# A change to a kernel

A Trainium2 kernel in raw Bass for eight cores. Each change is traced through the code before it is run; then its result is given, and at the end why.

## The reference

~~~python
import math
import jax, jax.numpy as jnp
from jax import lax
import numpy as np
D_MODEL = 1024
BATCH = 8
SEQ = 2048
DEPTH = 2
F32 = jnp.float32
EPS = 1e-6
N_SUB = 3
D_FF = ((8 * D_MODEL // 3 + 127) // 128) * 128
FFN_RES_WEIGHT = 0.5
D_MIX = D_MODEL
POOL_WINDOWS = (2, 4, 8, 16)
N_POOL = len(POOL_WINDOWS)
POOL_WIDTH = D_MIX // 2
POOL_GD = POOL_WIDTH // N_POOL
SGU_WIDTH = D_MIX // 2
SGU_HEADS = 4
SGU_HD = SGU_WIDTH // SGU_HEADS
CHUNK = 128
SSM_WIDTH = D_MIX
SSM_GROUP = 16
SSM_GROUPS = SSM_WIDTH // SSM_GROUP
SSM_STATE = 64
DT_MIN = 1e-3
DT_MAX = 1e-1
N_EVEN = (DEPTH + 1) // 2
N_ODD = DEPTH // 2
kernel_name = 'hybrid_pool_sgu_s5_macaron_adaln'
def rmsnorm(x, g):
    xf = x.astype(F32)
    y = xf * lax.rsqrt(jnp.mean(xf * xf, axis=-1, keepdims=True) + EPS)
    return (y * g.astype(F32)).astype(x.dtype)
def sublayer(x, fn, mod_k, g_pre, g_post, res_weight):
    shift, scale, gate = mod_k[:, 0, None, :], mod_k[:, 1, None, :], mod_k[:, 2, None, :]
    h = rmsnorm(x, g_pre) * (1.0 + scale) + shift
    y = rmsnorm(fn(h), g_post)
    return x + res_weight * gate * y
def swiglu(h, w_in, w_out):
    a, b = jnp.split(h @ w_in, 2, axis=-1)
    return (jax.nn.silu(a) * b) @ w_out
def pool_mixer(a, w_group, ch_scale):
    s_len = a.shape[1]
    cs = jnp.cumsum(a.astype(F32), axis=1)
    pos = jnp.arange(1, s_len + 1, dtype=F32)[None, :, None]
    diffs = []
    for g, w in enumerate(POOL_WINDOWS):
        sl = slice(g * POOL_GD, (g + 1) * POOL_GD)
        c_g = cs[..., sl]
        lagged = jnp.pad(c_g, ((0, 0), (w, 0), (0, 0)))[:, :s_len]
        mean = (c_g - lagged) / jnp.minimum(pos, float(w))
        diffs.append(mean - a[..., sl].astype(F32))
    d = jnp.stack(diffs, axis=2).astype(a.dtype)
    y = jnp.einsum('bsgi,gio->bsgo', d, w_group)
    return y.reshape(a.shape) * ch_scale
def sgu_mixer(z, ln_g, ln_b, w_s, b_s):
    u, v = jnp.split(z, 2, axis=-1)
    bsz, s_len, _ = u.shape
    vf = v.astype(F32).reshape(bsz, s_len, SGU_HEADS, SGU_HD)
    mu = jnp.mean(vf, axis=-1, keepdims=True)
    var = jnp.mean(jnp.square(vf - mu), axis=-1, keepdims=True)
    vn = ((vf - mu) * lax.rsqrt(var + EPS)).reshape(bsz, s_len, SGU_WIDTH) * ln_g + ln_b
    vn = vn.astype(u.dtype).reshape(bsz, s_len // CHUNK, CHUNK, SGU_HEADS, SGU_HD)
    causal = jnp.tril(jnp.ones((CHUNK, CHUNK), dtype=bool))
    w = jnp.where(causal[None], w_s, 0.0)
    s = jnp.einsum('hts,bcshd->bcthd', w, vn) + b_s.T[None, None, :, :, None]
    return u * s.reshape(bsz, s_len, SGU_WIDTH)
def s5_mixer(u, lam_re, lam_im, b_re, b_im, c_re, c_im, d_skip, log_dt, w_glu):
    bsz, s_len, _ = u.shape
    lam = lax.complex(lam_re.astype(F32), lam_im.astype(F32))
    dt = jnp.exp(log_dt.astype(F32))[:, None]
    lam_bar = jnp.exp(lam * dt)
    bmat = lax.complex(b_re.astype(F32), b_im.astype(F32))
    b_bar = ((lam_bar - 1.0) / lam)[..., None] * bmat
    cmat = lax.complex(c_re.astype(F32), c_im.astype(F32))
    uf = u.astype(F32)
    ug = uf.reshape(bsz, s_len, SSM_GROUPS, SSM_GROUP).astype(jnp.complex64)
    bu = jnp.einsum('gpn,bsgn->bsgp', b_bar, ug)
    a_seq = jnp.broadcast_to(lam_bar, (1, s_len) + lam_bar.shape)
    def combine(left, right):
        a_l, x_l = left
        a_r, x_r = right
        return a_r * a_l, a_r * x_l + x_r
    _, states = lax.associative_scan(combine, (a_seq, bu), axis=1)
    y = jnp.einsum('gnp,bsgp->bsgn', cmat, states).real.reshape(bsz, s_len, SSM_WIDTH)
    y = y + d_skip.astype(F32) * uf
    g = jax.nn.gelu(y).astype(u.dtype)
    a, b = jnp.split(g @ w_glu, 2, axis=-1)
    return a * jax.nn.sigmoid(b)
def setup_inputs(seed: int = 0) -> dict:
    key = jax.random.key(seed)
    ks = iter(jax.random.split(key, 32))
    def nrm(shape, scale):
        return jax.random.normal(next(ks), shape, F32) * scale
    D = D_MODEL
    x = nrm((BATCH, SEQ, D), 1.0)
    c = nrm((BATCH, D), 1.0)
    ada_w = nrm((DEPTH, D, N_SUB * 3 * D), 0.5 * D ** -0.5)
    ada_b = nrm((DEPTH, N_SUB * 3 * D), 0.02)
    norm_pre = 1.0 + nrm((DEPTH, N_SUB, D), 0.02)
    norm_post = 1.0 + nrm((DEPTH, N_SUB, D), 0.02)
    ffn_w_in = nrm((DEPTH, 2, D, 2 * D_FF), D ** -0.5)
    ffn_w_out = nrm((DEPTH, 2, D_FF, D), D_FF ** -0.5)
    ab_w_in = nrm((N_EVEN, D, POOL_WIDTH + 2 * SGU_WIDTH), D ** -0.5)
    pool_w = nrm((N_EVEN, N_POOL, POOL_GD, POOL_GD), POOL_GD ** -0.5)
    pool_scale = 1.0 + nrm((N_EVEN, POOL_WIDTH), 0.1)
    sgu_ln_g = 1.0 + nrm((N_EVEN, SGU_WIDTH), 0.02)
    sgu_ln_b = nrm((N_EVEN, SGU_WIDTH), 0.02)
    sgu_w = nrm((N_EVEN, SGU_HEADS, CHUNK, CHUNK), 0.5 * CHUNK ** -0.5)
    sgu_b = 1.0 + nrm((N_EVEN, SGU_HEADS, CHUNK), 0.02)
    ab_w_out = nrm((N_EVEN, POOL_WIDTH + SGU_WIDTH, D), (POOL_WIDTH + SGU_WIDTH) ** -0.5)
    ssm_w_in = nrm((N_ODD, D, SSM_WIDTH), D ** -0.5)
    n_idx = jnp.arange(SSM_STATE, dtype=F32)
    ssm_lam_re = -0.5 + nrm((N_ODD, SSM_GROUPS, SSM_STATE), 0.01)
    ssm_lam_im = jnp.pi * n_idx + nrm((N_ODD, SSM_GROUPS, SSM_STATE), 0.01)
    ssm_b_re = nrm((N_ODD, SSM_GROUPS, SSM_STATE, SSM_GROUP), (2 * SSM_GROUP) ** -0.5)
    ssm_b_im = nrm((N_ODD, SSM_GROUPS, SSM_STATE, SSM_GROUP), (2 * SSM_GROUP) ** -0.5)
    ssm_c_re = nrm((N_ODD, SSM_GROUPS, SSM_GROUP, SSM_STATE), SSM_STATE ** -0.5)
    ssm_c_im = nrm((N_ODD, SSM_GROUPS, SSM_GROUP, SSM_STATE), SSM_STATE ** -0.5)
    ssm_d = nrm((N_ODD, SSM_WIDTH), 1.0)
    ssm_log_dt = jax.random.uniform(next(ks), (N_ODD, SSM_GROUPS), F32,
                                    math.log(DT_MIN), math.log(DT_MAX))
    ssm_w_glu = nrm((N_ODD, SSM_WIDTH, 2 * D), SSM_WIDTH ** -0.5)
    return {'x': x, 'c': c, 'ada_w': ada_w, 'ada_b': ada_b,
            'norm_pre': norm_pre, 'norm_post': norm_post,
            'ffn_w_in': ffn_w_in, 'ffn_w_out': ffn_w_out,
            'ab_w_in': ab_w_in, 'pool_w': pool_w, 'pool_scale': pool_scale,
            'sgu_ln_g': sgu_ln_g, 'sgu_ln_b': sgu_ln_b, 'sgu_w': sgu_w, 'sgu_b': sgu_b,
            'ab_w_out': ab_w_out, 'ssm_w_in': ssm_w_in,
            'ssm_lam_re': ssm_lam_re, 'ssm_lam_im': ssm_lam_im,
            'ssm_b_re': ssm_b_re, 'ssm_b_im': ssm_b_im,
            'ssm_c_re': ssm_c_re, 'ssm_c_im': ssm_c_im,
            'ssm_d': ssm_d, 'ssm_log_dt': ssm_log_dt, 'ssm_w_glu': ssm_w_glu}
def reference(x, c, ada_w, ada_b, norm_pre, norm_post, ffn_w_in, ffn_w_out,
              ab_w_in, pool_w, pool_scale, sgu_ln_g, sgu_ln_b, sgu_w, sgu_b, ab_w_out,
              ssm_w_in, ssm_lam_re, ssm_lam_im, ssm_b_re, ssm_b_im, ssm_c_re, ssm_c_im,
              ssm_d, ssm_log_dt, ssm_w_glu):
    cond = jax.nn.silu(c)
    for l in range(DEPTH):
        mod = (cond @ ada_w[l] + ada_b[l]).reshape(-1, N_SUB, 3, D_MODEL)
        i = l // 2
        x = sublayer(x, lambda h: swiglu(h, ffn_w_in[l, 0], ffn_w_out[l, 0]),
                     mod[:, 0], norm_pre[l, 0], norm_post[l, 0], FFN_RES_WEIGHT)
        if l % 2 == 0:
            def mix(h):
                z = h @ ab_w_in[i]
                y_a = pool_mixer(z[..., :POOL_WIDTH], pool_w[i], pool_scale[i])
                y_b = sgu_mixer(jax.nn.gelu(z[..., POOL_WIDTH:]), sgu_ln_g[i], sgu_ln_b[i],
                                sgu_w[i], sgu_b[i])
                return jnp.concatenate([y_a, y_b], axis=-1) @ ab_w_out[i]
        else:
            def mix(h):
                return s5_mixer(h @ ssm_w_in[i], ssm_lam_re[i], ssm_lam_im[i],
                                ssm_b_re[i], ssm_b_im[i], ssm_c_re[i], ssm_c_im[i],
                                ssm_d[i], ssm_log_dt[i], ssm_w_glu[i])
        x = sublayer(x, mix, mod[:, 1], norm_pre[l, 1], norm_post[l, 1], 1.0)
        x = sublayer(x, lambda h: swiglu(h, ffn_w_in[l, 1], ffn_w_out[l, 1]),
                     mod[:, 2], norm_pre[l, 2], norm_post[l, 2], FFN_RES_WEIGHT)
    return x
~~~

## The kernel

This version passes the check below. Parts that the changes do not touch are left out, as marked.

~~~python
import contextlib
import numpy as np
import concourse.bass as bass
import concourse.mybir as mybir
from concourse.bass_utils import run_bass_kernel_spmd
F32 = mybir.dt.float32
BF16 = mybir.dt.bfloat16
AF = mybir.ActivationFunctionType
ALU = mybir.AluOpType
D = 1024
S = 2048
HS = 1024
DFF = 2816
NM = 22
EPS = 1e-6
ENGS = ("pe", "act", "dve", "pool", "sp")
ORDER = [(0, 0, 0.5), (0, 1, 1.0), (0, 2, 0.5), (1, 0, 0.5), (1, 1, 1.0), (1, 2, 0.5)]
GRAN = 256
TABLE_SET = {AF.Silu: "silu", AF.Sin: "silu", AF.Ln: "nle", AF.Exp: "nle", AF.Gelu_apprx_tanh: "gelu", AF.Sigmoid: "sig"}
def heap_push(h, item):
    h.append(item)
    i = len(h) - 1
    while i > 0 and h[i] < h[(i - 1) // 2]:
        j = (i - 1) // 2
        h[i], h[j] = h[j], h[i]
        i = j
# ... lines 27 to 43 left out
    def __init__(self, ap, key, n, space, f32):
        self.ap, self.key, self.n, self.space, self.f32 = ap, key, n, space, f32
class Prog:
    def __init__(self, nc):
        self.nc = nc
        self.ops = []
        self.last_w = {}
        self.readers = {}
        self.chan_last = {}
        self.batch_last = {}
    def granules(self, keys):
        out = []
        for name, lo, hi in keys:
            out.extend((name, g) for g in range(lo // GRAN, (hi + GRAN - 1) // GRAN))
        return out
    def op(self, eng, fn, reads=(), writes=(), chan=None, cost=100.0, cls=1, fset=None, nbytes=0, batch=None, tgt=0.0, after=()):
        i = len(self.ops)
        deps = set(after)
        gw = self.granules(writes)
        gr = self.granules(reads)
        for k in gr:
            w = self.last_w.get(k)
            if w is not None:
                deps.add(w)
        for k in gw:
            w = self.last_w.get(k)
            if w is not None:
                deps.add(w)
            deps.update(self.readers.get(k, ()))
        deps.discard(i)
        if chan is not None:
            for d in list(deps):
                if self.ops[d]["batch"] == (chan, batch):
                    deps.discard(d)
                    deps |= self.ops[d]["deps"]
        o = dict(i=i, eng=eng, fn=fn, deps=deps, order=set(), chan=chan, cost=cost, cls=cls, fset=fset, nbytes=nbytes,
                 sig=False, cnt=None, batch=(chan, batch), tgt=tgt)
        if chan is not None:
            if chan in self.chan_last:
                o["order"].add(self.chan_last[chan])
            self.chan_last[chan] = i
            self.batch_last[(chan, batch)] = i
        self.ops.append(o)
        for k in gr:
            self.readers.setdefault(k, []).append(i)
        for k in gw:
            self.last_w[k] = i
            self.readers[k] = []
        return i
    def finish_batches(self):
        for o in self.ops:
            extra = set()
            for d in o["deps"]:
                p = self.ops[d]
                if p["chan"] is not None and not (o["chan"] == p["chan"] and o["batch"] == p["batch"]):
                    extra.add(self.batch_last[p["batch"]])
            o["deps"] |= extra
            if o["i"] in o["deps"]:
                raise ValueError("a batch waits for itself")
            if any(d > o["i"] for d in o["deps"]):
                raise ValueError("a batch is split by its reader")
    def schedule(self):
        ops = self.ops
# ... lines 107 to 167 left out
    def emit(self, final_wait_eng="sp"):
        nc = self.nc
        ops = [self.ops[i] for i in self.seq]
# ... lines 171 to 178 left out
        waits = {}
        for o in ops:
            e = o["eng"]
            need = {}
            for d in o["deps"]:
                p = self.ops[d]
                if p["chan"] is not None:
                    key = ("chan", p["chan"])
                    need[key] = max(need.get(key, 0), upto[d])
                else:
                    if p["eng"] == "pe" and e == "pe":
                        continue
                    key = ("eng", p["eng"])
# ... lines 192 to 194 left out
            for key, val in need.items():
                rank = val if key[0] == "chan" else pos[val]
                if seen[e].get(key, -1) >= rank:
                    continue
                seen[e][key] = rank
                if key[0] == "eng":
                    self.ops[val]["sig"] = True
                ws.append((key, val))
            waits[o["i"]] = ws
        cnt = {e: 0 for e in ENGS}
        for o in ops:
            if o["chan"] is None and o["sig"]:
                cnt[o["eng"]] += 1
                o["cnt"] = cnt[o["eng"]]
        with contextlib.ExitStack() as st:
            esem = {e: st.enter_context(nc.semaphore("s_" + e)) for e in ENGS}
            csem = {c: st.enter_context(nc.semaphore("c_%d" % i)) for i, c in enumerate(total)}
            block = st.enter_context(nc.Block())
            def make(e):
                def body(eng):
                    for o in ops:
                        if o["eng"] != e:
                            continue
                        for key, val in waits[o["i"]]:
                            if key[0] == "chan":
                                eng.wait_ge(csem[key[1]], val)
                            else:
                                eng.wait_ge(esem[key[1]], self.ops[val]["cnt"])
                        inst = o["fn"](eng)
                        if o["chan"] is not None:
                            inst.then_inc(csem[o["chan"]], 16)
                        elif o["sig"]:
                            inst.then_inc(esem[e], 1)
# ... lines 228 to 233 left out
            block.vector(make("dve"))
            block.gpsimd(make("pool"))
            block.sync(make("sp"))
class Sb:
    def __init__(self, handle, name, nbytes):
        self.name, self.nbytes = name, nbytes
        self.h = {True: handle, False: handle.bitcast(BF16)}
    def view(self, off, dims, f32, p0, np_):
        sz = 4 if f32 else 2
        if off % sz:
            raise ValueError("alignment")
        w = self.nbytes // sz
        e = off // sz
        lo = e + sum(min(0, s * (c - 1)) for s, c in dims)
        hi = e + sum(max(0, s * (c - 1)) for s, c in dims) + 1
# ... lines 249 to 252 left out
        for _, c in dims:
            n *= c
        return View(ap, (self.name, lo * sz, hi * sz), n, "sb", f32)
    def f(self, off, dims, p0=0, np_=128):
        return self.view(off, dims, True, p0, np_)
    def b(self, off, dims, p0=0, np_=128):
        return self.view(off, dims, False, p0, np_)
def build():
    nc = bass.Bass("TRN2", target_bir_lowering=False)
    def din(name, shape):
        return nc.dram_tensor(name, list(shape), F32, kind="ExternalInput").ap()
# ... lines 264 to 268 left out
    d_npost = din("npost_r", [128, 2, 3, 8])
    d_win = din("win_r", [2, 2, NM, 128, 2048])
    d_wout = din("wout_r", [2, 2, 8, 128, NM * 128])
    d_abp = din("abp_r", [2, 128, 2048])
    d_abu = din("abu_r", [2, 128, 2048])
# ... lines 274 to 294 left out
    Ud = [nc.dram_tensor("Ud_scr%d" % p, [1024, 1024], BF16, kind="Internal").ap() for p in range(2)]
    Yd = [nc.dram_tensor("Yd_scr%d" % p, [1024, 1024], BF16, kind="Internal").ap() for p in range(2)]
    Kd = nc.dram_tensor("Kd_scr", [16, 64 * 240], BF16, kind="Internal").ap()
    Bd = nc.dram_tensor("Bd_scr", [128, 8192], BF16, kind="Internal").ap()
    Cd = nc.dram_tensor("Cd_scr", [128, 8192], BF16, kind="Internal").ap()
    Xs = [nc.dram_tensor("Xs_scr%d" % p, [1024, 1024], F32, kind="Internal").ap() for p in range(2)]
    Ad = nc.dram_tensor("Ad_scr", [128, 672], F32, kind="Internal").ap()
    d_out = nc.dram_tensor("outT", [D, S], F32, kind="ExternalOutput").ap()
    st = contextlib.ExitStack()
    with st:
        def sb(name, nbytes):
            return Sb(st.enter_context(nc.sbuf_tensor(name, [128, nbytes // 4], F32)), name, nbytes)
        NRING = 5
        X = sb("xT_sb", 65536)
        U = sb("Ureg", 45056)
        Y = sb("Yreg", 32768)
        H = [sb("HA", 16384), sb("HB", 16384)]
        RING = sb("ring", NRING * 4096)
        SQ = sb("sqt", 2048)
        RS = sb("rstd", 8192)
        COND = sb("cond", 2048)
        CST = sb("consts", 3840)
        ps_t = st.enter_context(nc.psum_tensor("ps", [128, 4096], F32))
        ps_h = {True: ps_t, False: ps_t.bitcast(BF16)}
        def PS(bank, col=0, dims=((1, 512),), f32=True, p0=0, np_=128):
            w = 4096 if f32 else 8192
            per = w // 8
            ap = bass.AP(ps_h[f32], p0 * w + bank * per + col, [[w, np_]] + [list(d) for d in dims])
            n = 1
            for _, c in dims:
                n *= c
            hi = col + sum(s * (c - 1) for s, c in dims)
            return View(ap, ("ps", bank * GRAN, (bank + hi // per + 1) * GRAN), n, "ps", f32)
        P = Prog(nc)
        def keys(*views):
            return [v.key for v in views if isinstance(v, View)]
        def raw(v):
            return v.ap if isinstance(v, View) else v
        def rw(outs, ins):
            r = keys(*ins)
            return r, keys(*outs) + [k for k in r if k[0] == "ps"]
        def mm(o, l, r, start=True, stop=True, cls=0):
            P.op("pe", lambda e: e.matmul(o.ap, l.ap, r.ap, start=start, stop=stop), reads=keys(l, r), writes=keys(o),
                 cost=max(60.0, r.n / 2.4 + 3.0) * (4 if r.f32 else 1), cls=cls)
        def tr(o, i, ident, cls=-1):
            P.op("pe", lambda e: e.transpose(o.ap, i.ap, ident.ap), reads=keys(i, ident), writes=keys(o), cost=120.0, cls=cls)
        def act(o, i, func, bias=0.0, scale=1.0, cls=1):
            r, w = rw([o], [i, bias, scale])
            c = 186.0 + 0.833 * i.n + (93.0 if isinstance(bias, View) else 0) + (93.0 if isinstance(scale, View) else 0)
            P.op("act", lambda e: e.activation(out=o.ap, in_=i.ap, func=func, bias=raw(bias), scale=raw(scale)),
                 reads=r, writes=w, cost=c, cls=cls, fset=TABLE_SET.get(func))
        def tt(o, a, b, op, cls=1):
            r, w = rw([o], [a, b])
            P.op("dve", lambda e: e.tensor_tensor(out=o.ap, in0=a.ap, in1=b.ap, op=op), reads=r, writes=w,
                 cost=(a.n + 151) / 0.96, cls=cls)
        def stt(o, a, s, b, op0, op1, cls=1):
            r, w = rw([o], [a, s, b])
            P.op("dve", lambda e: e.scalar_tensor_tensor(out=o.ap, in0=a.ap, scalar=raw(s), in1=b.ap, op0=op0, op1=op1),
                 reads=r, writes=w, cost=(a.n + 200) / 0.96, cls=cls)
        def ts(o, a, s1, s2, op0, op1=None, cls=1):
            r, w = rw([o], [a, s1, s2])
            if op1 is None:
                fn = lambda e: e.tensor_scalar(out=o.ap, in0=a.ap, scalar1=raw(s1), scalar2=None, op0=op0)
            else:
                fn = lambda e: e.tensor_scalar(out=o.ap, in0=a.ap, scalar1=raw(s1), scalar2=raw(s2), op0=op0, op1=op1)
            P.op("dve", fn, reads=r, writes=w, cost=(a.n / 2 + 151) / 0.96, cls=cls)
        def cp(o, a, cls=1):
            r, w = rw([o], [a])
            P.op("dve", lambda e: e.tensor_copy(out=o.ap, in_=a.ap), reads=r, writes=w, cost=(a.n / 2 + 151) / 0.96, cls=cls)
        def ms(o, val, cls=1):
            P.op("dve", lambda e: e.memset(o.ap, val), writes=keys(o), cost=(o.n + 100) / 0.96, cls=cls)
        def dma(q, o, i, chan, batch, nbytes, reads=(), writes=(), cls=1, tgt=0.0):
            P.op(q, lambda e: e.dma_start(out=raw(o), in_=raw(i)), reads=list(reads) + keys(i), writes=list(writes) + keys(o),
                 chan=chan, batch=batch, cost=530.0 if q == "pool" else 60.0, nbytes=nbytes, cls=cls, tgt=tgt)
        c_off = [0]
        def const(nbytes):
            o = c_off[0]
            c_off[0] += (nbytes + 63) // 64 * 64
            if c_off[0] > CST.nbytes:
                raise ValueError("consts")
            return o
        o_ones, o_ident = const(256), const(256)
        o_adab, o_npre, o_npost = const(576), const(192), const(192)
        o_mod, o_gs, o_coef = const(576), const(192), const(192)
        o_halo = const(256)
        o_inv, o_psc, o_lng, o_lnb = const(64), const(16), const(16), const(16)
        o_bn, o_mv, o_ln = const(192), const(256), const(128)
        o_carry = const(256)
        ones = CST.b(o_ones, [[1, 128]])
        ident = CST.b(o_ident, [[1, 128]])
        modc = lambda s, i, n=1: CST.f(o_mod + (s * 24 + i) * 4, [[1, n]])
        gsc = lambda s, k, n=1: CST.f(o_gs + (s * 8 + k) * 4, [[1, n]])
        coefc = lambda s, k, n=1: CST.f(o_coef + (s * 8 + k) * 4, [[1, n]])
        x_at = lambda k, t, n=512: X.f((t // HS) * 32768 + k * 4096 + (t % HS) * 4, [[1, n]])
        h_at = lambda p, k, t, n=512: H[p].b(k * 2048 + t * 2, [[1, n]])
        y_at = lambda k, nn, n=512, yb=None: (yb or Y).f(k * 4096 + nn * 2048, [[1, n]])
        u_at = lambda m, nn: U.b(m * 2048 + nn * 1024, [[1, 512]])
        ring_n = [0]
        batch_n = [0]
        def bat():
            batch_n[0] += 1
            return batch_n[0]
        def ring_load(src, n, f32=False):
            s = ring_n[0] % NRING
            ring_n[0] += 1
            v = (RING.f if f32 else RING.b)(s * 4096, [[1, n]])
            dma("sp" if f32 else "pool", v, src, ("ring", s, f32), bat(), 128 * n * 4)
            return s
        rb = lambda s, off, n=128: RING.b(s * 4096 + off * 2, [[1, n]])
        ms(ones, 1.0 / 1024.0)
        b0 = bat()
        ctmp = Y.f(28672, [[1, 1024]])
        dma("sp", ctmp, d_c, "cond", b0, 524288)
        for n in range(2):
            b1 = bat()
            for k in range(8):
                dma("sp", x_at(k, n * 512), d_x[k * 128:(k + 1) * 128, n * 512:(n + 1) * 512], "x%d" % n, b1, 262144)
        act(COND.b(0, [[1, 1024]]), ctmp, AF.Silu)
        def mod_tile(s, mt, slot_view):
            l, sub, _ = ORDER[s]
            o = modc(s, mt)
            P.op("dve", lambda e: e.scalar_tensor_tensor(out=slot_view.ap, in0=slot_view.ap, scalar=1.0, in1=COND.b(0, [[1, 1024]]).ap,
                                                         op0=ALU.mult, op1=ALU.mult, accum_out=o.ap),
                 reads=keys(slot_view, COND.b(0, [[1, 1024]])), writes=keys(slot_view, o), cost=1400.0, cls=0)
        def mod_fin(s, which):
            l, sub, rw_ = ORDER[s]
            ab = lambda lo, n: CST.f(o_adab + (l * 72 + sub * 24 + lo) * 4, [[1, n]])
            np_ = lambda o: CST.f(o + (l * 24 + sub * 8) * 4, [[1, 8]])
            if which == 0:
                tt(modc(s, 0, 16), modc(s, 0, 16), ab(0, 16), ALU.add)
                stt(gsc(s, 0, 8), modc(s, 8, 8), 1.0, np_(o_npre), ALU.add, ALU.mult)
            else:
                tt(modc(s, 16, 8), modc(s, 16, 8), ab(16, 8), ALU.add)
                stt(coefc(s, 0, 8), modc(s, 16, 8), float(rw_), np_(o_npost), ALU.mult, ALU.mult)
        for i in range(16):
            mt = (i + 8) % 16
            v = U.f((i % 11) * 4096, [[1, 1024]])
            dma("sp", v, d_ada[0, mt], ("adaU", i % 11), bat(), 524288)
            mod_tile(0, mt, v)
        bs = bat()
        for o_, src, n in ((o_adab, d_adab, 144), (o_npre, d_npre, 48), (o_npost, d_npost, 48), (o_inv, d_invfix, 16),
                           (o_psc, d_pscale, 4), (o_lng, d_lng, 4), (o_lnb, d_lnb, 4)):
            dims = [[72, 2], [1, 72]] if n == 144 else ([[24, 2], [8, 3], [1, 8]] if n == 48 else [[1, n]])
            dma("sp", CST.f(o_, dims), src, "small", bs, 128 * n * 4)
        dma("pool", ident, d_ident, "ident", bat(), 65536)
        mod_fin(0, 0)
        mod_queue = []
# ... lines 442 to 446 left out
        def mod_feed(rate):
            mod_acc[0] += rate
            while mod_queue and (mod_acc[0] >= 1.0 or mod_queue[0][1] in ("a", "b")):
                s_, mt = mod_queue.pop(0)
                if mt == "a":
                    mod_fin(s_, 0)
                elif mt == "b":
                    mod_fin(s_, 1)
                else:
                    l, sub, _ = ORDER[s_]
                    slot = ring_load(d_ada[l, sub * 24 + mt], 1024, f32=True)
                    mod_tile(s_, mt, RING.f(slot * 4096, [[1, 1024]]))
                    mod_acc[0] -= 1.0
        def mod_need(s_, part):
            while (s_, part) in mod_queue:
                mod_acc[0] = max(mod_acc[0], 0.0)
                mod_feed(1.0)
        sq_n = [0]
        def sq_slot():
            sq_n[0] += 1
            return SQ.b((sq_n[0] % 2) * 1024, [[1, 512]])
        def pre_norm(s, p, yb=None):
            mod_need(s, "a")
            for nn in range(2):
                for k in range(8):
                    q = sq_slot()
                    act(q, x_at(k, p * HS + nn * 512), AF.Square)
                    mm(PS(6 + nn), ones, q, start=(k == 0), stop=(k == 7), cls=-1)
            for nn in range(2):
                r = RS.f(4096 + nn * 2048, [[1, 512]])
                act(r, PS(6 + nn), AF.Ln, bias=EPS)
                act(r, r, AF.Exp, scale=-0.5, cls=-2)
            for nn in range(2):
                r = RS.f(4096 + nn * 2048, [[1, 512]])
                for k in range(8):
                    tt(y_at(k, nn, yb=yb), x_at(k, p * HS + nn * 512), r, ALU.mult)
                    act(h_at(p, k, nn * 512), y_at(k, nn, yb=yb), AF.Identity, bias=modc(s, k), scale=gsc(s, k))
        def post_norm(s, p, perm=False, store=False, yb=None, blocks=((0, 512, 0), (512, 512, 1))):
            mod_need(s, "b")
            r2 = {}
            for t, n, bk in blocks:
                r2[t] = RS.f(t * 4, [[1, n]])
                act(r2[t], PS(4 + bk, 0, [[1, n]]), AF.Ln, bias=EPS)
                act(r2[t], r2[t], AF.Exp, scale=-0.5, cls=-2)
            for t, n, bk in blocks:
                for k in range(8):
                    y = (yb or Y).f(k * 4096 + t * 4, [[1, n]])
                    stt(y, y, coefc(s, k), r2[t], ALU.mult, ALU.mult)
                    if perm:
                        xv = X.f(p * 32768 + k * 4096 + t // 128 * 4, [[1, 4], [8, 128]])
                        tt(xv, xv, (yb or Y).f(k * 4096 + t * 4, [[128, 4], [1, 128]]), ALU.add)
                    else:
                        xv = x_at(k, p * HS + t, n)
                        tt(xv, xv, y, ALU.add)
                    if store:
                        dma("sp", d_out[k * 128:(k + 1) * 128, p * HS + t:p * HS + t + n], xv, ("out", p), 0, 512 * n,
                            writes=[("out", (k * 8 + p * 4 + t // 256) * GRAN, (k * 8 + p * 4 + (t + n) // 256) * GRAN)])
        def evac(bank, j, nn):
            act(y_at(j, nn), PS(bank), AF.Copy, cls=0)
            q = sq_slot()
            tt(q, PS(bank), y_at(j, nn), ALU.mult, cls=0)
            mm(PS(4 + nn), ones, q, start=(j == 0), stop=(j == 7), cls=-1)
        def win(s, p, feed, lo=0, hi=NM):
            l, sub, _ = ORDER[s]
            f = 0 if sub == 0 else 1
            for m in range(lo, hi):
                slot = ring_load(d_win[l, f, m], 2048)
                for nn in range(2):
                    pa, pb = nn * 2, nn * 2 + 1
                    for which, bank in ((0, pa), (1, pb)):
                        for k in range(8):
                            mm(PS(bank), rb(slot, k * 256 + which * 128), h_at(p, k, nn * 512), start=(k == 0), stop=(k == 7))
                    act(u_at(m, nn), PS(pa), AF.Silu, cls=0)
                    tt(u_at(m, nn), PS(pb), u_at(m, nn), ALU.mult, cls=0)
                mod_feed(feed)
        def wout(s, p, feed):
            l, sub, _ = ORDER[s]
            f = 0 if sub == 0 else 1
            for j in range(8):
                base = (j % 2) * 2
                for half in range(2):
                    slot = ring_load(d_wout[l, f, j, :, half * 1408:(half + 1) * 1408], 1408)
                    for nn in range(2):
                        for kk in range(11):
                            m = half * 11 + kk
                            mm(PS(base + nn), rb(slot, kk * 128), u_at(m, nn), start=(m == 0), stop=(m == NM - 1))
                for nn in range(2):
                    evac(base + nn, j, nn)
                mod_feed(feed)
        def wout_last(s, p):
            l, sub, _ = ORDER[s]
            f = 0 if sub == 0 else 1
            place = [(H[0], i * 2816) for i in range(5)] + [(X, i * 2816) for i in range(11)]
            for i in range(16):
                buf, off = place[i]
                j, half = i // 2, i % 2
                dma("pool", buf.b(off, [[1, 1408]]), d_wout[l, f, j, :, half * 1408:(half + 1) * 1408], ("wl", i), bat(), 720896)
            cnt = 0
            for t, n, bk in ((0, 512, 0), (512, 256, 1), (768, 256, 2)):
                bk = 4 + bk
                for j in range(8):
                    bank = cnt % 4
                    cnt += 1
                    for m in range(NM):
                        buf, off = place[j * 2 + m // 11]
                        mm(PS(bank, 0, [[1, n]]), buf.b(off + (m % 11) * 256, [[1, 128]]), U.b(m * 2048 + t * 2, [[1, n]]), start=(m == 0), stop=(m == NM - 1))
                    y = Y.f(j * 4096 + t * 4, [[1, n]])
                    act(y, PS(bank, 0, [[1, n]]), AF.Copy, cls=0)
                    sq_n[0] += 1
                    q = SQ.b((sq_n[0] % 2) * 1024, [[1, n]])
                    tt(q, PS(bank, 0, [[1, n]]), y, ALU.mult, cls=0)
                    mm(PS(bk, 0, [[1, n]]), ones, q, start=(j == 0), stop=(j == 7), cls=-1)
                post_norm(s, p, store=True, blocks=((t, n, bk - 4),))
        PI = float(np.pi)
        def s5_setup():
            b1 = bat()
            so = {}
            off = [0]
            def alloc(nm, nbytes):
                so[nm] = off[0]
                off[0] += (nbytes + 255) // 256 * 256
            for nm in ("lamre", "lamim", "dt", "ar", "ai", "mag", "s2", "sn", "cs", "Lr", "Li", "nr", "den", "qr", "qi", "t0", "t1"):
                alloc(nm, 128)
            alloc("pw", 2304)
            alloc("pwr", 2048)
            alloc("A", 2688)
            alloc("bb", 6144 + 128)
            alloc("cre", 2048)
            alloc("cim", 2048)
            alloc("cpr", 2304)
            alloc("cpi", 2304)
            sm = lambda nm: Y.f(so[nm], [[1, 32]])
            for nm, src in (("lamre", d_lamre), ("lamim", d_lamim), ("dt", d_logdt)):
                dma("sp", sm(nm), src, "s5p", b1, 16384)
            for nm, src in (("cre", d_cre), ("cim", d_cim)):
                dma("sp", Y.f(so[nm], [[1, 512]]), src, "s5p", b1, 262144)
            HB = H[1]
            o_bre, o_bim, o_o, o_k, o_t, o_bp, o_cs, o_bs = 0, 2048, 0, 2304, 6144, 8448, 10496, 12544
            o_dd = 28672
            dma("sp", HB.f(o_bre, [[1, 512]]), d_bre, "s5p", b1, 262144)
            dma("sp", HB.f(o_bim, [[1, 512]]), d_bim, "s5p", b1, 262144)
            if off[0] > o_dd:
                raise ValueError("setup %d" % off[0])
            ce = dict(cls=2)
            def t_(o, a, b, op):
                tt(o, a, b, op, **ce)
            act(sm("dt"), sm("dt"), AF.Exp, cls=2)
            t_(sm("ar"), sm("lamre"), sm("dt"), ALU.mult)
            t_(sm("ai"), sm("lamim"), sm("dt"), ALU.mult)
            act(sm("mag"), sm("ar"), AF.Exp, cls=2)
            act(sm("sn"), sm("ai"), AF.Sin, scale=0.125, cls=2)
# ... lines 598 to 607 left out
            t_(sm("den"), sm("den"), sm("t0"), ALU.add)
            P.op("dve", lambda e: e.reciprocal(out=sm("den").ap, in_=sm("den").ap), reads=keys(sm("den")), writes=keys(sm("den")), cost=250.0, cls=2)
            t_(sm("qr"), sm("nr"), sm("lamre"), ALU.mult)
            t_(sm("t0"), sm("Li"), sm("lamim"), ALU.mult)
# ... lines 612 to 617 left out
            def cmul(orr, oi, ar_, ai_, br_, bi_, t, o):
                t_(t, ai_, bi_, ALU.mult)
                t_(o, ar_, br_, ALU.mult)
                t_(orr, o, t, ALU.subtract)
                t_(t, ai_, br_, ALU.mult)
                t_(o, ar_, bi_, ALU.mult)
                t_(oi, o, t, ALU.add)
# ... lines 625 to 649 left out
            for lev in range(7):
                ts(At(lev, 1), At(lev, 2), -1.0, None, ALU.mult, **ce)
                if lev < 6:
# ... lines 653 to 655 left out
                    stt(At(lev + 1, 2), At(lev, 0), 2.0, At(lev, 2), ALU.mult, ALU.mult, **ce)
            dma("sp", Ad, Y.f(so["A"], [[1, 672]]), "s5st", 0, 344064, writes=[("Ad", 0, GRAN)])
            dma("sp", Y.f(o_dd, [[1, 1024]], 0, 16), d_dd, "dd", bat(), 65536)
            for hf in range(2):
                ms(HB.b(o_k + hf * 1920, [[240, 4], [1, 112]], 0, 16), 0.0, **ce)
            for pb in range(8):
# ... lines 662 to 672 left out
                for im, nm, sc in ((0, "cpr", 1.0), (1, "cpi", -1.0)):
                    act(HB.b(o_cs + im * 256, [[256, 4], [1, 128]]), Y.f(so[nm] + 64, [[144, 4], [1, 128]]), AF.Copy, scale=sc, cls=2)
                dma("sp", Cd[:, pb * 1024:(pb + 1) * 1024], HB.b(o_cs, [[1, 1024]]), "s5c", bat(), 262144, writes=[("Cd", pb * GRAN, (pb + 1) * GRAN)])
                for pp in range(4):
                    for im in range(2):
                        tr(PS(7, (pp * 2 + im) * 128, [[1, 128]], f32=False), HB.b(o_bp + im * 1024 + pp * 256, [[1, 128]]), ident)
                act(HB.b(o_bs, [[1, 1024]]), PS(7, 0, [[1, 1024]], f32=False), AF.Copy, cls=2)
                dma("sp", Bd[:, pb * 1024:(pb + 1) * 1024], HB.b(o_bs, [[1, 1024]]), "s5b", bat(), 262144, writes=[("Bd", pb * GRAN, (pb + 1) * GRAN)])
                for pp in range(4):
                    for g2 in range(2):
# ... lines 683 to 689 left out
                for g2 in range(2):
                    ko = o_k + 224 + g2 * 480
                    act(HB.b(ko, [[480, 4], [1, 128]], 0, 16), PS(4 + g2, 0, [[128, 4], [1, 128]], np_=16), AF.Copy, cls=2)
                    tt(HB.b(ko, [[480, 4], [1, 16]], 0, 16), PS(4 + g2, 0, [[128, 4], [1, 16]], np_=16),
                       Y.f(o_dd + pb * 512 + g2 * 64, [[32, 4], [1, 16]], 0, 16), ALU.add, cls=2)
                dma("sp", Kd[:, pb * 1920:(pb + 1) * 1920], HB.b(o_k, [[1, 1920]], 0, 16), "s5k", bat(), 61440, writes=[("Kd", pb * 8 * GRAN, (pb + 1) * 8 * GRAN)])
        UO = 32768
        o_A, o_W0, o_W1, o_d, o_E, o_wm, o_pw = UO, UO + 2304, UO + 4608, UO + 6912, UO + 7936, UO + 9984, UO + 11008
# ... lines 698 to 704 left out
        def mixer0_prep():
            b = bat()
            sg, bs, tri = U.f(16384, [[1, 512]]), U.f(18432, [[1, 512]]), U.f(20480, [[1, 128]])
            dma("sp", sg, d_sguw, "m0", b, 262144)
            dma("sp", bs, d_bsb, "m0", b, 262144)
            dma("sp", tri, d_tri, "m0", b, 65536)
            dma("pool", U.b(o_pw, [[1, 512]]), d_poolw, "poolw", bat(), 262144)
            tt(U.b(o_wm, [[128, 4], [1, 128]]), U.f(16384, [[128, 4], [1, 128]]), U.f(20480, [[0, 4], [1, 128]]), ALU.mult)
            mm(PS(7), ones, U.b(o_wm, [[1, 512]]), cls=-1)
# ... lines 714 to 720 left out
        def vhat(p, tc, hd):
            return (Y.b(16384 + tc * 1024 + hd * 256, [[1, 128]]) if p == 0 else H[0].b(tc * 1024 + hd * 256, [[1, 128]]))
        def abin_v(p):
            slots = [ring_load(d_abv[i], 2048) for i in range(2)]
            for tc in range(8):
# ... lines 726 to 729 left out
                for hd in range(4):
                    v = Y.f(tc * 2048 + hd * 512, [[1, 128]])
                    bn = CST.f(o_bn + (tc % 2) * 96 + hd * 24, [[1, 6]])
                    mv = CST.f(o_mv + (tc * 4 + hd) * 8, [[1, 2]])
                    P.op("dve", lambda e, v=v, bn=bn: e.bn_stats(out=bn.ap, in_=v.ap), reads=keys(v), writes=keys(bn), cost=250.0)
                    P.op("dve", lambda e, mv=mv, bn=bn: e.bn_aggr(out=mv.ap, in_=bn.ap), reads=keys(bn), writes=keys(mv), cost=120.0)
            rs = CST.f(o_ln, [[1, 32]])
            act(rs, CST.f(o_mv + 4, [[2, 32]]), AF.Ln, bias=EPS)
            act(rs, rs, AF.Exp, scale=-0.5, cls=-2)
            for tc in range(8):
                for hd in range(4):
                    i = tc * 4 + hd
                    ts(vhat(p, tc, hd), Y.f(tc * 2048 + hd * 512, [[1, 128]]), CST.f(o_mv + i * 8, [[1, 1]]), CST.f(o_ln + i * 4, [[1, 1]]),
                       ALU.subtract, ALU.mult)
        def pool(p):
            slot = None
            for g in range(4):
# ... lines 747 to 772 left out
        def abin_u(p):
            for g in range(4):
                if g % 2 == 0:
                    slot = ring_load(d_abu[g // 2], 2048)
                for nn in range(2):
                    bank = (g % 2) * 2 + nn
                    for k in range(8):
                        mm(PS(bank), rb(slot, k * 256 + (g % 2) * 128), h_at(p, k, nn * 512), start=(k == 0), stop=(k == 7))
                    act(yc(p, 4 + g, nn * 512), PS(bank), AF.Gelu_apprx_tanh, cls=0)
        def sgu(p):
            for hd in range(4):
                for nn in range(2):
                    bank = 6 + nn
                    for q in range(4):
                        mm(PS(bank, q * 128, [[1, 128]]), vhat(p, nn * 4 + q, hd), wm(hd), cls=-1)
                    stt(PS(bank, 0, [[128, 4], [1, 128]]), PS(bank, 0, [[128, 4], [1, 128]]), lng(hd),
                        U.f(o_E + hd * 512, [[0, 4], [1, 128]]), ALU.mult, ALU.add)
                    o = yc(p, 4 + hd, nn * 512)
                    tt(o, PS(bank), o, ALU.mult)
        def about(p):
            for j in range(8):
                if j % 2 == 0:
                    slot = ring_load(d_about[j // 2], 2048)
                base = (j % 2) * 2
                for nn in range(2):
                    for k in range(8):
                        mm(PS(base + nn), rb(slot, k * 256 + (j % 2) * 128), yc(p, k, nn * 512), start=(k == 0), stop=(k == 7))
                    evac(base + nn, j, nn)
        o_T, o_B, o_C, o_At = 0, 4096, 8192, 12288
        o_tmp, o_xb, o_u8 = 16384, 20480, 24576
        def ssm_in(p):
            R, base = (Y, 0) if p == 0 else (U, 32768)
            for mt in range(8):
# ... lines 806 to 813 left out
                dma("sp", Ud[p][mt * 128:(mt + 1) * 128, :], R.b(us, [[1, 1024]]), ("ud", mt % 2), bat(), 262144,
                    writes=[("Ud%d" % p, mt * GRAN, (mt + 1) * GRAN)])
        def spill(p):
            b = bat()
            for k in range(8):
                dma("sp", Xs[p][k * 128:(k + 1) * 128, :], X.f(p * 32768 + k * 4096, [[1, 1024]]), "spill", b, 524288,
                    writes=[("Xs", (p * 8 + k) * GRAN, (p * 8 + k + 1) * GRAN)])
        def reload(p):
            for k in range(8):
                dma("sp", X.f(p * 32768 + k * 4096, [[1, 1024]]), Xs[p][k * 128:(k + 1) * 128, :], ("rel", k), bat(), 524288,
                    reads=[("Xs", (p * 8 + k) * GRAN, (p * 8 + k + 1) * GRAN)])
        def s5(p):
            HT = H[p]
# ... lines 827 to 829 left out
            u8 = lambda blk, gl: X.b(o_u8 + (blk % 2) * 4096 + gl * 256, [[1, 128]])
            dma("sp", HT.f(o_At, [[1, 672]]), Ad, "at", bat(), 344064, reads=[("Ad", 0, GRAN)])
            if p == 0:
                ms(CST.f(o_carry, [[1, 64]]), 0.0)
            def load(blk):
                b = bat()
                for j in range(8):
                    dma("sp", X.b(o_u8 + (blk % 2) * 4096, [[128, 16], [1, 128]], j * 16, 16), uv[:, blk * 16:(blk + 1) * 16, j, :],
                        ("u8", blk % 2), b, 65536, reads=[("Ud%d" % p, blk * 2 * GRAN, (blk + 1) * 2 * GRAN)])
                dma("sp", HT.b(o_B, [[1, 2048]]), Bd[:, blk * 2048:(blk + 1) * 2048], "tb", bat(), 524288, reads=[("Bd", blk * 2 * GRAN, (blk * 2 + 2) * GRAN)])
            def sphase(blk):
                xo = (blk % 2) * 8192
                for pp in range(8):
                    bank = 4 + (pp // 2) % 2
                    for im in range(2):
                        for g2 in range(2):
                            mm(PS(bank, (pp % 2) * 256 + im * 128, [[1, 128]], p0=g2 * 64, np_=64),
                               HT.b(o_B + ((pp * 2 + im) * 128 + g2 * 64) * 2, [[1, 64]]), u8(blk, pp * 2 + g2), cls=-1)
                    if pp % 2 == 1:
                        for q in range(2):
                            act(X.f(xo + (pp - 1 + q) * 4, [[8, 2], [16, 128]]), PS(bank, q * 256, [[128, 2], [1, 128]]), AF.Copy)
            def scan(blk):
                xo = (blk % 2) * 8192
                def aw(lev, w, n):
                    o = o_At + (lev * 96 + w * 32 + blk * 8) * 4
                    if w == 0:
                        return HT.f(o, [[0, n], [0, 2], [1, 8]])
                    return HT.f(o, [[0, n], [32, 2], [1, 8]])
                def step(lev, dst, src, srcs, n):
                    t1 = X.f(o_tmp, [[16, n], [8, 2], [1, 8]])
                    t2 = X.f(o_tmp + 2048, [[16, n], [8, 2], [1, 8]])
                    tt(t1, aw(lev, 0, n), src, ALU.mult, cls=2)
                    tt(t2, aw(lev, 1, n), srcs, ALU.mult, cls=2)
                    f = lambda o: X.f(o, [[1, 16 * n]])
                    tt(f(o_tmp), f(o_tmp), f(o_tmp + 2048), ALU.add, cls=2)
                    tt(dst, dst, t1, ALU.add, cls=2)
                xs = lambda c, st_, n: X.f(xo + c * 64, [[16 * st_, n], [8, 2], [1, 8]])
                xw = lambda c, st_, n: X.f(xo + c * 64 + 32, [[16 * st_, n], [-8, 2], [1, 8]])
                def level(lev, dst, src, n):
                    d2 = 2 << lev
                    for lo in range(0, n, 32):
                        c = min(32, n - lo)
                        step(lev, xs(dst + lo * d2, d2, c), xs(src + lo * d2, d2, c), xw(src + lo * d2, d2, c), c)
# ... lines 873 to 885 left out
            def yphase(blk):
                b = bat()
                for j in range(8):
                    dma("sp", HT.b(o_T, [[128, 16], [1, 128]], j * 16, 16), kv[:, blk * 16:(blk + 1) * 16, (7 - j) * 16:(7 - j) * 16 + 128],
                        "tt", b, 65536, reads=[("Kd", blk * 16 * GRAN, (blk + 1) * 16 * GRAN)])
                dma("sp", HT.b(o_C, [[1, 2048]]), Cd[:, blk * 2048:(blk + 1) * 2048], "tc", bat(), 524288, reads=[("Cd", blk * 2 * GRAN, (blk * 2 + 2) * GRAN)])
                ys = (blk % 2) * 8192
                for q in range(2):
# ... lines 894 to 902 left out
                    for g2 in range(2):
                        act(X.b(ys + (q * 8 + g2) * 256, [[256, 4], [1, 128]]), PS(7 - g2), AF.Gelu_apprx_tanh)
                b = bat()
                for j in range(8):
                    dma("sp", yv[:, blk * 16:(blk + 1) * 16, j, :], X.b(ys, [[128, 16], [1, 128]], j * 16, 16), ("yd", blk % 2), b, 65536,
                        writes=[("Yd%d" % p, blk * 2 * GRAN, (blk * 2 + 2) * GRAN)])
            load(0)
            sphase(0)
# ... lines 911 to 916 left out
        def load_g(p):
            for k in range(8):
                dma("sp", H[0].b(k * 2048, [[1, 1024]]), Yd[p][k * 128:(k + 1) * 128, :], ("g", k), bat(), 262144,
                    reads=[("Yd%d" % p, k * GRAN, (k + 1) * GRAN)])
        def glu(yb):
            for j2 in range(8):
# ... lines 923 to 935 left out
        for n in range(2, 4):
            b1 = bat()
            for k in range(8):
                dma("sp", x_at(k, n * 512), d_x[k * 128:(k + 1) * 128, n * 512:(n + 1) * 512], "x%d" % n, b1, 262144)
        s5_setup()
        pre_norm(0, 1)
        win(0, 0, 0.5)
        wout(0, 0, 1.0)
        win(0, 1, 1.0)
        post_norm(0, 0)
        pre_norm(1, 0)
# ... lines 947 to 950 left out
        abin_v(0)
        pool(0)
        abin_u(0)
        abin_v(1)
        pool(1)
        sgu(0)
        about(0)
# ... lines 958 to 960 left out
        pre_norm(2, 0)
        about(1)
        win(2, 0, 1.0)
        post_norm(1, 1)
        pre_norm(2, 1)
        wout(2, 0, 0.0)
        win(2, 1, 1.0)
        post_norm(2, 0)
        pre_norm(3, 0)
        wout(2, 1, 0.0)
        win(3, 0, 1.0)
        post_norm(2, 1)
        pre_norm(3, 1)
        wout(3, 0, 0.0)
        post_norm(3, 0)
        spill(0)
        pre_norm(4, 0)
        win(3, 1, 1.0, 0, 9)
        ssm_in(0)
        s5(0)
        win(3, 1, 1.0, 9, NM)
        wout(3, 1, 0.0)
        post_norm(3, 1)
        pre_norm(4, 1)
        load_g(0)
        reload(0)
        glu(U)
        ssm_in(1)
        post_norm(4, 0, perm=True, yb=U)
        spill(0)
        pre_norm(5, 0)
        s5(1)
        win(5, 0, 1.0)
        load_g(1)
        glu(X)
        post_norm(4, 1, perm=True, yb=X)
        pre_norm(5, 1, yb=X)
        reload(0)
        wout(5, 0, 0.0)
        win(5, 1, 0.0)
        post_norm(5, 0, store=True)
        wout_last(5, 1)
        P.finish_batches()
        P.schedule()
        P.emit()
    return nc
def prep_shared(inp):
    f = np.float32
    out = {}
    aw = np.asarray(inp["ada_w"], f)
    out["ada_r"] = np.ascontiguousarray(aw.reshape(2, 1024, 72, 128).transpose(0, 2, 3, 1))
    out["adab_r"] = np.ascontiguousarray(np.asarray(inp["ada_b"], f).reshape(2, 72, 128).transpose(2, 0, 1))
    out["npre_r"] = np.ascontiguousarray(np.asarray(inp["norm_pre"], f).reshape(2, 3, 8, 128).transpose(3, 0, 1, 2))
    out["npost_r"] = np.ascontiguousarray(np.asarray(inp["norm_post"], f).reshape(2, 3, 8, 128).transpose(3, 0, 1, 2))
    wi = np.asarray(inp["ffn_w_in"], f)
    wi = wi.reshape(2, 2, 8, 128, 2, NM, 128)
    out["win_r"] = np.ascontiguousarray(wi.transpose(0, 1, 5, 3, 2, 4, 6)).reshape(2, 2, NM, 128, 2048)
    wo = np.asarray(inp["ffn_w_out"], f).reshape(2, 2, NM, 128, 8, 128)
    out["wout_r"] = np.ascontiguousarray(wo.transpose(0, 1, 4, 3, 2, 5)).reshape(2, 2, 8, 128, NM * 128)
    ab = np.ascontiguousarray(np.asarray(inp["ab_w_in"], f)[0].reshape(8, 128, 6, 256).transpose(2, 1, 0, 3)).reshape(6, 128, 2048)
    out["abp_r"] = np.ascontiguousarray(ab[0:2])
    out["abu_r"] = np.ascontiguousarray(ab[2:4])
    out["abv_r"] = np.ascontiguousarray(np.asarray(inp["ab_w_in"], f)[0][:, 1024:].reshape(2, 4, 128, 512).transpose(0, 2, 1, 3)).reshape(2, 128, 2048)
    out["about_r"] = np.ascontiguousarray(np.asarray(inp["ab_w_out"], f)[0].reshape(8, 128, 4, 256).transpose(2, 1, 0, 3)).reshape(4, 128, 2048)
    out["poolw_r"] = np.ascontiguousarray(np.asarray(inp["pool_w"], f)[0].transpose(1, 0, 2)).reshape(128, 512)
    out["pscale_r"] = np.ascontiguousarray(np.asarray(inp["pool_scale"], f)[0].reshape(4, 128).T)
    out["lng_r"] = np.ascontiguousarray(np.asarray(inp["sgu_ln_g"], f)[0].reshape(4, 128).T)
    out["lnb_r"] = np.ascontiguousarray(np.asarray(inp["sgu_ln_b"], f)[0].reshape(4, 128).T)
    out["sguw_r"] = np.ascontiguousarray(np.asarray(inp["sgu_w"], f)[0].transpose(2, 0, 1)).reshape(128, 512)
    out["bsb_r"] = np.ascontiguousarray(np.broadcast_to(np.asarray(inp["sgu_b"], f)[0][None], (128, 4, 128))).reshape(128, 512)
    ii = np.arange(128)
    out["tri_c"] = (ii[:, None] <= ii[None, :]).astype(f)
    out["invfix_c"] = np.ascontiguousarray(np.broadcast_to((1.0 / np.arange(1, 17, dtype=np.float64)).astype(f)[None], (128, 16)))
    out["ident_c"] = np.eye(128, dtype=f)
    out["ssmin_r"] = np.ascontiguousarray(np.asarray(inp["ssm_w_in"], f)[0].reshape(8, 128, 4, 256).transpose(2, 1, 0, 3)).reshape(4, 128, 2048)
    wg = np.asarray(inp["ssm_w_glu"], f)[0].reshape(8, 128, 2, 8, 128)
    out["glu_r"] = np.ascontiguousarray(wg.transpose(3, 1, 0, 2, 4)).reshape(8, 128, 2048)
    pl = lambda a: np.ascontiguousarray(np.asarray(a, f)[0].reshape(32, 2, 64).transpose(1, 2, 0).reshape(128, 32))
    out["lamre_r"] = pl(inp["ssm_lam_re"]); out["lamim_r"] = pl(inp["ssm_lam_im"])
    out["logdt_r"] = np.ascontiguousarray(np.broadcast_to(np.asarray(inp["ssm_log_dt"], f)[0].reshape(32, 2)[:, :, None], (32, 2, 64)).transpose(1, 2, 0).reshape(128, 32))
    pb_ = lambda a: np.ascontiguousarray(np.asarray(a, f)[0].reshape(32, 2, 64, 16).transpose(1, 2, 0, 3).reshape(128, 512))
# ... lines 1042 to 1050 left out
_NC_CACHE = {}
# ... lines 1052 to 1068 left out
~~~

## The check

Each version is built for the chip and then run in the instruction-level simulator with its race detector on. The run must end, and the outputs must be finite and agree with the reference within bounds. A version can fail by a data race, a semaphore race, a deadlock, NaN or inf, wrong values, a read of memory that it has not written, or a refusal by the build. The simulator fills memory that was never written with NaN and refuses most reads of bytes that still belong to an earlier tile.

## Change 1, to the kernel above

~~~diff
--- before.py
+++ after.py
@@ -363,9 +363,9 @@
             P.op("dve", lambda e: e.tensor_copy(out=o.ap, in_=a.ap), reads=r, writes=w, cost=(a.n / 2 + 151) / 0.96, cls=cls)
         def ms(o, val, cls=1):
             P.op("dve", lambda e: e.memset(o.ap, val), writes=keys(o), cost=(o.n + 100) / 0.96, cls=cls)
-        def dma(q, o, i, chan, batch, nbytes, reads=(), writes=(), cls=1, tgt=0.0):
+        def dma(q, o, i, chan, batch, nbytes, reads=(), writes=(), cls=1, tgt=0.0, after=()):
             P.op(q, lambda e: e.dma_start(out=raw(o), in_=raw(i)), reads=list(reads) + keys(i), writes=list(writes) + keys(o),
-                 chan=chan, batch=batch, cost=530.0 if q == "pool" else 60.0, nbytes=nbytes, cls=cls, tgt=tgt)
+                 chan=chan, batch=batch, cost=530.0 if q == "pool" else 60.0, nbytes=nbytes, cls=cls, tgt=tgt, after=after)
         c_off = [0]
         def const(nbytes):
             o = c_off[0]
@@ -533,14 +533,11 @@
                 for nn in range(2):
                     evac(base + nn, j, nn)
                 mod_feed(feed)
+        place = [(H[0], i * 2816) for i in range(5)] + [(X, i * 2816) for i in range(11)]
+        def load_last(i, after):
+            buf, off = place[i]
+            dma("pool", buf.b(off, [[1, 1408]]), d_wout[1, 1, i // 2, :, i % 2 * 1408:(i % 2 + 1) * 1408], ("wl", i), bat(), 720896, after=after)
         def wout_last(s, p):
-            l, sub, _ = ORDER[s]
-            f = 0 if sub == 0 else 1
-            place = [(H[0], i * 2816) for i in range(5)] + [(X, i * 2816) for i in range(11)]
-            for i in range(16):
-                buf, off = place[i]
-                j, half = i // 2, i % 2
-                dma("pool", buf.b(off, [[1, 1408]]), d_wout[l, f, j, :, half * 1408:(half + 1) * 1408], ("wl", i), bat(), 720896)
             cnt = 0
             for t, n, bk in ((0, 512, 0), (512, 256, 1), (768, 256, 2)):
                 bk = 4 + bk
@@ -555,6 +552,8 @@
                     sq_n[0] += 1
                     q = SQ.b((sq_n[0] % 2) * 1024, [[1, n]])
                     tt(q, PS(bank, 0, [[1, n]]), y, ALU.mult, cls=0)
+                    if t == 0:
+                        load_last(8 + j, [len(P.ops) - 1])
                     mm(PS(bk, 0, [[1, n]]), ones, q, start=(j == 0), stop=(j == 7), cls=-1)
                 post_norm(s, p, store=True, blocks=((t, n, bk - 4),))
         PI = float(np.pi)
@@ -997,8 +996,11 @@
         pre_norm(5, 1, yb=X)
         reload(0)
         wout(5, 0, 0.0)
-        win(5, 1, 0.0)
         post_norm(5, 0, store=True)
+        for m in range(NM):
+            win(5, 1, 0.0, m, m + 1)
+            if m >= 5 and m % 2 == 1 and m < 21:
+                load_last((m - 5) // 2, [len(P.ops) - 1])
         wout_last(5, 1)
         P.finish_batches()
         P.schedule()
~~~

### Trace

1. Hunks in order.
 - `dma(...)` gains `after=()` and passes it to `P.op`.
 - `place` and a new `load_last(i, after)` move out of `wout_last`. They touch H[0] bytes 0..14080, X bytes 0..30976, channels `("wl", i)` and the source `d_wout[1, 1, ...]`. The loop issuing all 16 loads ahead of the matmuls is removed.
 - In the `t == 0` pass of `wout_last`, `load_last(8 + j, ...)` is issued after the DVE `tt`.
 - In the main sequence, `post_norm(5, 0, store=True)` comes before `win(5, 1)`. The latter is split into 22 one-trip calls, with `load_last((m - 5) // 2, ...)` at odd m from 5 to 19.

2. Does `after` reach the dependency set correctly? `deps = set(after)` takes a list of op indices. `[len(P.ops) - 1]` is the op recorded last, so its index is below the new one. `if any(d > o["i"] ...)` in `finish_batches` is not tripped by it. Every caller that does not name `after` gets the empty tuple. Each edge points backwards in recording order, so the edge adds no cycle.

3. Source and sizes. `ORDER[5]` is (1, 2, 0.5), so the removed code had l = 1 and f = 1, matching `d_wout[1, 1, ...]`. `i % 2 * 1408:(i % 2 + 1) * 1408` gives 0:1408 or 1408:2816, as before. Each destination is 1408 bf16 elements, 2816 bytes. H[0] ends at 5 * 2816 = 14080 of 16384. The X places end at 11 * 2816 = 30976, below the p = 1 half at 32768. The queue is still the pool queue with an F32 source and a BF16 destination; the Trainium skill's page "DMA: Bandwidth & Descriptors" gives casts to GpSimd's software path. That is legal.

4. Moved `post_norm(5, 0)`. It reads PSUM banks 4 and 5, Y and X half 0. Banks 4 and 5 are filled by `evac` in `wout(5, 0)`, recorded just before. `win(5, 1)` uses banks 0 to 3, U and H[1], so neither feeds the other. `reload(0)` stands before both, and `pre_norm(5, 1, yb=X)`, which scratches X half 0, stands before `reload(0)`. The move keeps its data. `mod_need(5, "b")` is still called at the start of `post_norm`.

5. Split `win`. For m = 0, `win(5, 1, 0.0, 0, 1)` takes one trip; m = 10 takes `range(10, 11)`; m = 21 takes `range(21, 22)`. Together they cover 0..21 once. `ring_n` is global, so ring slots keep cycling through 5. Feed is 0.0 each time, and the same `mod_feed` calls occur in number.

6. First eight loads. m = 5 gives i = 0, m = 7 gives 1, m = 11 gives 3, m = 15 gives 5 and m = 19 gives 7; m = 21 is shut out by `m < 21`. So places 0..7 are loaded, all recorded before `wout_last`. Places 0..4 overwrite H[0], whose last recorded readers are in `win(5, 0)`; `deps.update(self.readers.get(k, ()))` orders the load behind them. Places 5..7 overwrite X 0..8448, read by the p = 0 output stores. Those stores share batch `("out", 0), 0`, and `extra.add(self.batch_last[p["batch"]])` adds the last of them, already recorded because `post_norm(5, 0)` now comes earlier. This is ordered, and the batch is not split by its reader.

7. Last eight loads against their readers. In `wout_last`, the matmuls for j read `place[j * 2 + m // 11]`, thus places 2j and 2j + 1, before `load_last(8 + j, ...)` of the same trip.
 - j = 0 reads 0, 1, then loads 8.
 - j = 1 reads 2, 3, then loads 9.
 - j = 2 reads 4, 5, then loads 10.
 - j = 3 reads 6, 7, then loads 11.
 - j = 4 reads 8, 9 (loaded at j = 0, 1), then loads 12.
 - j = 5 reads 10, 11 (loaded at 2, 3), then loads 13.
 - j = 6 reads 12, 13 (loaded at 4, 5), then loads 14.
 - j = 7 reads 14 (loaded at 6) and 15, and only afterwards loads 15.

8. Is place 15 loaded anywhere earlier? The main loop stops at i = 7, and the only other call is `load_last(8 + j, ...)`, which reaches 15 only at j = 7. So for t = 0, j = 7, m = 11..21, the stationary operand is read before its weights are requested. Could the scheduler lift the load ahead? The load writes granules that those matmuls have in `readers`, so it depends on them, and it also has the `tt` of j = 7 in `after`. It must follow on every schedule. The passes t = 512 and t = 768 see the right weights.

9. What are the stale bytes? Place 15 is X bytes 10 * 2816 = 28160 to 30976. Half 0 of X holds fp32 rows of 4096 bytes per k. The range is k = 6, tokens 896..1023, and k = 7, tokens 0..575: the final residual stream of p = 0, written by `tt(xv, xv, y, ALU.add)` in `post_norm(5, 0)`. It was written, and the read waits for that write through `last_w`. The overwrite waits for the read through `readers`. So neither an unwritten read nor a race arises; X is one tensor, so no other tile is involved.

10. Finite or not? The view is `buf.b(...)`, BF16. Half of the 1408 elements per partition are the low 16 bits of an fp32 value, mantissa bits that are close to uniform after additions and multiplications. Taken as bf16, bits 14..7 are the exponent, all ones in 1 of 256 cases. There are 128 * 704 = 90112 such elements, so about 352 are NaN or inf, nearly all NaN since the 7-bit mantissa is seldom zero. Each makes its output row of `PS(bank)` NaN for all 512 tokens. Most of the 128 rows are hit.

11. Follow it on. `act(y, ..., AF.Copy)` puts the NaN into Y for j = 7; `tt(q, PS, y)` squares it; `mm(PS(4), ones, q, start=False)` sums over the partitions, so every partition of bank 4 becomes NaN. `post_norm` takes Ln and Exp of it, and `stt(y, y, coefc, r2[t])` multiplies all eight k by it. Output tokens 1024..1535 become NaN for all 1024 channels.

12. Remaining places. Load 8 + j depends on p = 0 stores and on its `tt`; its channel is used once, and its readers wait through `last_w`. X above 32768 is read and stored by p = 1 alone, and 30976 rounds up to the granule end at 30976 exactly (121 * 256). Banks 4, 5 and 6 in `wout_last` are unchanged. The bodies of `schedule`, `emit`, `make` and `view` are partly left out; the finding rests only on recorded order, which `op` prints in full.

13. Weighing. The one fault found holds on every schedule: the eighth trip reads place 15 ahead of its own load. Tracked dependencies keep it free of race and deadlock, and the bytes are written fp32 data read as bf16. Garbage weights could have been merely wrong values, but the low halves of fp32 numbers make NaN patterns practically certain, and the ones-matmul spreads them. The forecast is that NaN appears in the PSUM result and then in the output.

Verdict before the run: it produces NaN or inf (chance of passing: 3 in 100).

### Result

The version produced NaN or inf.

~~~text
NonfiniteError: xT_sb has 29 nan elements, 0.177001953125%
~~~

## Trying a fix

Steps 8 to 10 found this fault: place 15 is read one load early. 29 of 16384 `xT_sb` elements (0.177%) is one 128 by 128 bf16 stationary operand, near the expected 32 NaN patterns. Every place must load before its readers; starting one load earlier supplies that.

~~~diff
--- before.py
+++ after.py
@@ -553,6 +553,6 @@
                     q = SQ.b((sq_n[0] % 2) * 1024, [[1, n]])
                     tt(q, PS(bank, 0, [[1, n]]), y, ALU.mult, cls=0)
-                    if t == 0:
-                        load_last(8 + j, [len(P.ops) - 1])
+                    if t == 0 and j < 7:
+                        load_last(9 + j, [len(P.ops) - 1])
                     mm(PS(bk, 0, [[1, n]]), ones, q, start=(j == 0), stop=(j == 7), cls=-1)
                 post_norm(s, p, store=True, blocks=((t, n, bk - 4),))
@@ -1000,5 +1000,5 @@
         for m in range(NM):
             win(5, 1, 0.0, m, m + 1)
-            if m >= 5 and m % 2 == 1 and m < 21:
+            if m >= 5 and m % 2 == 1:
                 load_last((m - 5) // 2, [len(P.ops) - 1])
         wout_last(5, 1)
~~~

The odd m from 5 to 21 load places 0 to 8, and j from 0 to 6 loads 9 to 15. Trip j reads up to 2j + 1 with places up to 8 + j loaded, so j = 7 just has 15. There are still 16 loads on 16 channels with unchanged bytes. Place 8 waits for the same output stores as places 5 to 7. The left-out scheduler lines are the remaining risk, and a small one, since every edge points backwards. Chance of passing: 94 in 100.

The patched version passed the check.

The run confirms that the eighth trip now finds all its weights; the patched version was not run on a chip. The patch cures the fault by recording loads 8 to 15 one step earlier; the `after` edges of change 1 stay, each on an earlier operation. All 16 loads stay spread over the two loops. Place 15 is now recorded in the trip j = 6, one before its first reader. Neither hunk was tested alone, and the printed lines show no other place to mend.

## Why change 1 failed

A place must be loaded, in recording order, before its first reader. Apart from the `after` edges, `op` builds dependencies from that order alone: a reader waits for `last_w`, and a later writer waits for the `readers`. Before the change the loop over `range(16)` recorded every load ahead of the first matmul of `wout_last`. By the code, a chip would multiply by the same wrong bytes and give a wrong output (not run).

The trace in hindsight. The forecast before the first run was right, by the true cause; steps 7 and 8 decided it, by setting each trip's reads against its load.

Step 10, "Most of the 128 rows are hit", is false. Low halves fall on even columns only, so at most 64 output rows can receive such a NaN; the ones matmul would spread it all the same.

Step 6, places 0..4, "whose last recorded readers are in `win(5, 0)`", is false. `load_g(1)` writes H[0] after that, and `glu(X)` follows, its body left out. The tracking still orders the load.

The result settles the doubt in step 10 between finite and not finite. It places the NaN in an operand in X; what steps 11 and 13 say of PSUM and the output was not run.

To carry over. When up-front weight loads are spread over a loop that consumes them, write for each place the trip that records its load and the trip that first reads it, the last place included: dependencies derived from recording order keep a late load late and report no race.
